# A change to a kernel

A Trainium2 kernel in raw Bass. Each change is traced through the code before it is run; then its result is given, and at the end why.

## The inputs

From the reference program:

~~~python
D_MODEL = 1024
BATCH = 1
SEQ = 512
DEPTH = 2
CHUNK = 64
N_META = 16
N_EVEN = (DEPTH + 1) // 2
N_ODD = DEPTH // 2
EPS = 1e-6
D_FF = 4 * D_MODEL
HG_HEADS = 4
HG_K = 128
HG_V = (D_MODEL // 2) // HG_HEADS
HG_KW = HG_HEADS * HG_K
HG_VW = HG_HEADS * HG_V
MLA_HEADS = 4
NOPE = 128
ROPE = 64
V_DIM = (D_MODEL // 2) // MLA_HEADS
QK_DIM = NOPE + ROPE
Q_RANK = 256
KV_RANK = 256
ROPE_THETA = 10000.0
Q_BLOCK = 128
IN_SPLITS = (HG_KW, 2 * HG_KW, 2 * HG_KW + HG_VW, 2 * HG_KW + 2 * HG_VW,
             2 * HG_KW + 2 * HG_VW + Q_RANK, 2 * HG_KW + 2 * HG_VW + Q_RANK + KV_RANK)
IN_COLS = 2 * HG_KW + 2 * HG_VW + Q_RANK + KV_RANK + ROPE
POOL_WINDOWS = (2, 4, 8, 16)
POOL_GROUPS = len(POOL_WINDOWS)
POOL_G = D_MODEL // POOL_GROUPS
DEPTH_2 = 1
N_MEM = 256
N_MIXERS = 3
MIXER_W = D_MODEL
GDN_DK = 128
GDN_DV = 128
GDN_HEADS = MIXER_W // GDN_DV
GDN_KW = GDN_HEADS * GDN_DK
GDN_VW = GDN_HEADS * GDN_DV
GDN_QKV = 2 * GDN_KW + GDN_VW
CONV_K = 4
ML_DQK = 64
def setup_inputs(seed=0):
    out = dict(first_inputs(seed))
    for name, value in second_inputs(seed + 1).items():
        if name != "x":
            out[name + "_2"] = value
    return out
def setup_inputs(seed=0):
    import zlib
    import numpy as np
    out = dict(_drawn_inputs(seed))
    spreads = {}
    factors = {'mlp_norm': 2.962,
     'hgrn_out_norm': 21.592,
     'mla_q_a_norm': 8.0,
     'mla_kv_a_norm': 8.0,
     'q_norm': 8.0,
     'k_norm': 8.0,
     'mem_norm_2': 26.268,
     'norm_pre_mix_2': 2.854,
     'norm_post_mix_2': 27.687,
     'norm_pre_ffn_2': 17.197,
     'norm_post_ffn_2': 37.112,
     'gdn_out_norm_2': 54.472,
     'pool_scale': 3.38}
    for name, (base, spread) in spreads.items():
        noise = np.random.default_rng([zlib.crc32(name.encode()), seed]).standard_normal(out[name].shape)
        drawn = base * np.exp(spread * noise) if base else spread * noise
        out[name] = __import__('jax').numpy.asarray(drawn.astype(out[name].dtype))
    for name, factor in factors.items():
        out[name] = (out[name] * factor).astype(out[name].dtype)
    return out
~~~

## The kernel

This version passes the check below. Parts that the changes do not touch are left out, as marked.

~~~python
import math
from contextlib import ExitStack
import concourse.bass as bass
import numpy as np
from concourse import mybir
F32 = mybir.dt.float32
LNEXP = "natural_log_exp_and_others"
FR = mybir.dt.float32r
U32 = mybir.dt.uint32
ALU = mybir.AluOpType
ACT = mybir.ActivationFunctionType
AXX = mybir.AxisListType.X
P = 128
D = 1024
KT = D // P
META = 16
SEQ = 512
L = META + SEQ
# ... lines 19 to 21 left out
HEADS = 4
NOPE, ROPE, RANK = 128, 64, 256
QK = NOPE + ROPE
# ... lines 25 to 27 left out
LEVELS = 7
MT = 4 * META
UNITS = HEADS * NCH
NMEM = 256
# ... lines 32 to 35 left out
SLOT = 8
NB = 4
BIG = -1.0e30
VEC = {}
_at = 0
for _n, _w in (("mix0", 8), ("mlp0", 8), ("mix1", 8), ("mlp1", 8), ("hg_out", 1), ("cq", 2), ("ckv", 2),
               ("qn", 1), ("qr", 1), ("kn", 1), ("kr", 1), ("pool", 8), ("mem", 8), ("pre_mix", 8), ("post_mix", 8),
               ("pre_ffn", 8), ("post_ffn", 8), ("gdn_out", 1), ("alog", 8), ("dtb", 8), ("conv", 24 * CONV)):
    VEC[_n] = _at
    _at += _w
NVEC = _at
FIRST = [("c%d" % x, 8) for x in range(4)] + [("kr", 4)] + [("z%d" % x, 8) for x in range(3)]
for _h in range(4):
    FIRST += [("qn%d" % _h, 2), ("qr%d" % _h, 1)]
FIRST += [("z3", 8), ("kn0", 2), ("kn1", 2), ("z4", 8), ("kn2", 2), ("kn3", 2)]
# ... lines 51 to 58 stand in the diff
    BLOCK0[_n], TILE0[_n] = _b, _t
# ... lines 60 to 69 stand in the diff
assert len(END_OF) == _t and END_OF[-1] == NBLOCKS
def last_tile(slot):
    return next(t for t, end in enumerate(END_OF) if end >= SLOT * (slot + 1))
ADDS = [7, 7, 6, 7, 6, 6, 0, 6]
SUMS = [1, 1, 1, 1, 1, 1, KT, 1]
# ... lines 75 to 78 left out
def tok(ap, n):
    if n == L:
        return ap.rearrange("p (h t) -> p h t", h=2)
    return ap[:, META:L] if n == SEQ and ap.shape[-1] == L else ap[:, 0:n]
def build(nc, xT, memT, W, vecs_d, masks_d, rope_d, gates_d, out):
    ctx = ExitStack()
    with ctx:
# ... lines 86 to 108 left out
        H = place("H", [P, KT, L], F32)
        u_at = base[0]
        scratch = u_at - NB * 2 * SLOT * P * 4 - KT * L * 4
        UH = place("UH", [P, KT, L], FR)
        UL = place("UL", [P, KT, L], FR)
        R = [place(f"R{c}", [P, L], F32) for c in range(2)]
# ... lines 115 to 117 left out
        vecs = place("vecs", [P, NVEC], F32)
        masks = place("masks", [P, LEVELS + 5, P], F32)
        zero = place("zero", [P, 1], F32)
        eps = place("eps", [P, 1], F32)
# ... lines 122 to 125 left out
        ones = masks[:, LEVELS + 2, :]
# ... lines 127 to 140 left out
        PP, PT, SR, RB = [PP0, PP1], [PT0, PT1], [SR0, SR1], [R[1], R2]
# ... lines 142 to 159 left out
        RL, SB, TD = [RL0, RL1], [SB0, SB1], [SB0, SB1]
        UX, W0, W1, DD0, DD1 = region(S0, ("UX", [P, KT, L], F32), ("W0", [P, 2, L], F32), ("W1", [P, 2, L], F32),
                                      ("DD0", [P, 2, L], F32), ("DD1", [P, 2, L], F32))
        DD = [DD0, DD1]
        END = (16512 + 212000) // 32 * 32
        KM, VMT = region(END - 8192, ("KM", [P, HEADS, NMEM], F32), ("VMT", [P, 2, 512], F32))
# ... lines 166 to 170 left out
        MEM, MSQ, MH, ML, RM, VM = region(
# ... lines 172 to 183 left out
        WU, PTD = region(scratch + 16384, ("WU", [P, 32, P], F32), ("PTD", [P, 32, P], F32))
# ... lines 185 to 187 left out
        KG = [KG0, KG1, KG2]
# ... lines 189 to 191 left out
        YG, RR, YT = [YG0, YG1], [RR0, RR1], [YT0, YT1]
# ... lines 193 to 211 left out
        GA, GS, GC = [GA0, GA1], [GS0, GS1], [GC0, GC1]
        ps = ctx.enter_context(nc.psum_tensor("ps", [P, 8, 512], F32))
# ... lines 214 to 218 left out
        tile_done = sem("tile_done")
        evac = [sem(f"evac{c}") for c in range(2)]
        consts_in, vecs_in, rope_in = sem("consts_in"), sem("vecs_in"), sem("rope_in")
        x_in = [sem(f"x_in{c}") for c in range(4)]
        zero_set = sem("zero_set")
        h_final, sq_done, sq_added = sem("h_final"), sem("sq_done"), sem("sq_added")
        sq_summed, r_ready = sem("sq_summed"), sem("r_ready")
        uh_done, u_done, r2_done = sem("uh_done"), sem("u_done"), sem("r2_done")
# ... lines 227 to 236 left out
        N = {n: sem(n) for n in ("mem_sq", "mem_sum", "mem_r", "mem_hi", "mem_lo", "mem_vt", "mem_vtc", "dd",
                                 "conv", "conv_silu", "ab", "ab_row", "ab_in", "ab_hi", "ab_lo", "ab_x", "ab_ln", "ab_g", "ab_exp",
                                 "l2_sq", "l2_sum", "l2_r", "l2_done", "ma_s", "ma_o",
                                 "ma_end", "om_hi", "om_lo", "y_t", "f_silu", "f_hh",
                                 "f_hid", "y_out")}
# ... lines 242 to 244 left out
        def psum(t, n, m=P):
            b = 2 * (t % 2)
            return ps[0:m, b:b + 2, 0:HALF] if n == L else ps[0:m, b, 0:n]
# ... lines 248 to 250 left out
        def evacuated(t):
            return evac[t % 2], t // 2 + 1 + FREE
# ... lines 253 to 255 left out
        def _(sp):
            sp.dma_start(H[:, 0:2, :], xT[:, 0:2, :]).then_inc(x_in[0], 16)
            sp.dma_start(vecs[:, :], vecs_d).then_inc(vecs_in, 16)
            sp.dma_start(raw[0][:, :, :], W[0]).then_inc(raw_in[0], 16)
            for c in range(1, 4):
                sp.dma_start(H[:, 2 * c:2 * c + 2, :], xT[:, 2 * c:2 * c + 2, :]).then_inc(x_in[c], 16)
# ... lines 262 to 275 left out
            gin, end = BLOCK0["gin"] // SLOT + NB, BLOCK0["wout2"] // SLOT + NB
# ... lines 277 to 280 left out
            sp.dma_start(spill, H[:, :, META:L]).then_inc(x_in[0], 16)
            for s in range(gin, end):
                refill(s, tile_done, TILE0["gin"] + s - gin + 1)
            sp.wait_ge(G["o"], 8)
            sp.dma_start(H[:, :, META:L], spill).then_inc(x_in[1], 16)
# ... lines 286 to 289 left out
            for k in range(KT):
                sp.wait_ge(N["y_out"], k + 1)
                sp.dma_start(out[:, k, :], H[:, k, META:L]).then_inc(out_done, 16)
            sp.wait_ge(out_done, 16 * KT)
        @block.gpsimd
        def _(pool):
            pool.memset(zero[:, :], 0.0).then_inc(zero_set, 1)
            pool.memset(eps[:, :], EPS).then_inc(zero_set, 1)
            pool.wait_ge(zero_set, 2)
            pool.wait_ge(N["ab_in"], 16)
            pool.tensor_tensor(ABH[:, :, :], ABW[:, :, :], zero[:, 0:1].rearrange("p (a b) -> p a b", a=1
                               ).to_broadcast([P, KT, 16]), ALU.add).then_inc(N["ab_hi"], 1)
            pool.wait_ge(N["ab_hi"], 1)
            pool.tensor_tensor(ABL[:, :, :], ABW[:, :, :], ABH[:, :, :].bitcast(F32), ALU.subtract
                               ).then_inc(N["ab_lo"], 1)
            for y in range(2 * HEADS):
# ... lines 306 to 311 stand in the diff
            pool.drain()
            pool.memset(XI[:, :, :].rearrange("p a b -> p (a b)")[:, 0:1024:33], 1.0).then_inc(G["clear"], 1)
            pool.wait_ge(tile_done, TILE0["wout2"])
            for p in range(2):
                for t in (T32, T64, A64, A32):
                    last = pool.memset(t[p][:, :, :], 0.0)
                last.then_inc(G["clear"], 1)
            pool.wait_ge(x_in[1], 32)
            for e in range(KT):
                pool.wait_ge(N["y_t"], e + 1)
                he = H[:, e, META:L]
                pool.tensor_tensor(he, he, GT[e % 2][:, META:L], ALU.add).then_inc(h_final, 1)
        @block.tensor
        def _(pe):
            class Stream:
                pos, tile, slots, tiles = 0, 0, 0, 0
            st = Stream()
            def take():
                s, b = st.pos // SLOT, st.pos % SLOT
                if b == 0:
                    pe.wait_ge(w_lo, s + 1 + st.slots)
                st.pos += 1
                gin = BLOCK0["gin"] <= st.pos - 1 < BLOCK0["wout2"]
# ... lines 335 to 348 left out
            def tile(ks, n, xh, xl, m=P, before=None, mid=None):
                t = st.tile
                pe.wait_ge(evac[t % 2], t // 2 + FREE + st.tiles // 2)
                dst = psum(t, n, m)
                for k in range(ks):
                    if before:
                        before(k)
                    wh, wl = take()
                    if n == L:
                        a, b = tok(xh(k), n), tok(xl(k), n)
                        for h in range(2):
                            mm = passes(dst[:, h, :], wh[:, 0:m], wl[:, 0:m], a[:, h, :], b[:, h, :], k == 0,
                                        k == ks - 1)
                    else:
                        mm = passes(dst, wh[:, 0:m], wl[:, 0:m], tok(xh(k), n), tok(xl(k), n), k == 0, k == ks - 1)
                    if mid and k == ks // 2 - 1:
                        mid()
                mm.then_inc(tile_done, 1)
                st.tile += 1
            def split_input(m):
                return lambda k: pe.wait_ge(u_done, 8 * (m - (m > 5)) + k + 1)
            def norm_sum(m):
                def ones_product(x, start, stop):
                    if m >= 3:
                        return pe.matmul(ps[:, 4, :], ones, x[:, META:L], start=start, stop=stop)
                    for h in range(2):
                        mm = pe.matmul(ps[:, 4 + h, 0:HALF], ones, x[:, h * HALF:(h + 1) * HALF], start=start, stop=stop)
                    return mm
                pe.wait_ge(sq_added, sum(ADDS[:m + 1]))
                mm = ones_product(total(m), True, ADDS[m] == KT - 1)
                if ADDS[m] < KT - 1:
                    pe.wait_ge(sq_done, KT * (m + 1))
                    mm = ones_product(SQ[1], False, True)
                mm.then_inc(sq_summed, 1)
            def norm_part(m, k):
                pe.wait_ge(sq_done, KT * m + k + 1)
                pe.matmul(ps[:, 4, :], ones, SQ[k % 2][:, META:L], start=k == 0, stop=k == KT - 1
                          ).then_inc(sq_summed, 1)
            def u(k):
# ... lines 388 to 393 stand in the diff
                        tile(KT, n, u, ul, before=split_input(m - 1) if j == 0 else None)
                    for e in range(8):
                        def hid_wait(f):
                            if e == 0:
                                pe.wait_ge(hid_done, 32 * layer + 8 * q + f + 1)
# ... lines 399 to 404 stand in the diff
            def columns(ap, c):
                return ap[:, c * P:(c + 1) * P]
            def hgrn_logs_turned(h):
                if h == 0:
                    pe.wait_ge(X["d"], 1)
# ... lines 410 to 416 left out
            def hgrn_decays(h, half):
# ... lines 418 to 426 left out
                mm.then_inc(X["D"], 1)
            def hgrn_sums(h):
# ... lines 429 to 432 left out
                mm.then_inc(X["D"], 1)
# ... lines 434 to 459 left out
            def hgrn_states(h):
# ... lines 461 to 463 left out
                mm.then_inc(X["st"], 1)
# ... lines 465 to 708 left out
            for c in (3, 4):
                pe.wait_ge(*evacuated(FT["vt%d" % c]))
# ... lines 711 to 719 left out
            for x in (14, 15):
                pe.wait_ge(*evacuated(FT["z%d" % x]))
# ... lines 722 to 727 left out
                    if e == 0 and k == HEADS:
                        pe.wait_ge(MX["dve"], 6)
                    if e == 0 and k >= HEADS:
                        pe.wait_ge(X["end"], k - HEADS + 1)
                return hook
# ... lines 733 to 752 stand in the diff
            mm.then_inc(N["mem_vt"], 1)
            mlp(4, SEQ, 1)
            pe.wait_ge(N["mem_vtc"], 1)
            pe.wait_ge(N["ab_lo"], 1)
            for k in range(KT):
                split_input(4)(k)
                mm = passes(ps[0:16, 7, :], ABH[:, k, :], ABL[:, k, :], tok(u(k), SEQ), tok(ul(k), SEQ), k == 0,
                            k == KT - 1)
            mm.then_inc(N["ab"], 1)
            norm_sum(4)
# ... lines 763 to 767 left out
            def gate_sums():
                pe.wait_ge(N["ab_g"], 1)
                pe.matmul(ps[:, 7, 128:160], upper, AB[:, 0, :], start=True, stop=True)
                pe.matmul(ps[:, 7, 160:192], ones, AB[:, 0, :], start=True, stop=True).then_inc(N["ab"], 1)
# ... lines 772 to 781 left out
            def head_norm(y, bank):
# ... lines 783 to 793 left out
                pe.matmul(ps[:, bank, :], ones, SQ[y % 2][:, META:L], start=True, stop=True).then_inc(N["l2_sum"], 1)
# ... lines 795 to 1048 left out
        def _(act):
# ... lines 1050 to 1071 left out
            def hi(m, k, vec):
                g = vecs[:, VEC[vec] + k:VEC[vec] + k + 1]
                c = META if m >= 3 else 0
                act.activation(UH[:, k, c:L], H[:, k, c:L], ACT.Copy, scale=g).then_inc(uh_done, 1)
            class Head:
                slot = 0
            def weights_hi(t, tiles=0, slots=0, to=None):
                to = to or min(END_OF[t] // SLOT + NB, NSLOTS)
                while Head.slot < to:
                    s = Head.slot
                    act.wait_ge(raw_in[s % NB], slots * (16 // NB) + 16 * (s // NB + 1))
                    if s >= NB:
                        act.wait_ge(tile_done, last_tile(s - NB) + 1 + tiles)
                    act.activation(whi[s % NB][:, :, :], raw[s % NB][:, :, :], ACT.Copy).then_inc(w_hi, 1)
                    Head.slot += 1
# ... lines 1087 to 1107 left out
            def c_rstd(x):
                r = (R2, R[1])[x]
                act.wait_ge(M["sum"], 2 * x + 2)
                act.activation(tok(r[:, :], L), ps[:, 4 + 2 * x:6 + 2 * x, 0:HALF], ACT.Ln, bias=eps[:, 0:1],
                               scale=1.0 / RANK)
# ... lines 1113 to 1181 left out
            def exps(x):
# ... lines 1183 to 1187 left out
                act.activation(PP[x % 2][0:n, 0:nk], flat[0:n, 2048:2048 + nk], ACT.Exp, bias=stat[0:n, j:j + 1],
                               scale=QK ** -0.5, accum_out=stat[0:n, 8 + j:9 + j]).then_inc(M["exp"], 1)
            def copies(x):
# ... lines 1191 to 1195 left out
                last = act.activation(PT[x % 2][0:META, 0, 0:n], flat[0:META, 3584 + P:3584 + P + n], ACT.Copy)
                if j:
                    last = act.activation(PT[x % 2][:, 1:j + 1, :].rearrange("p c v -> p (c v)"),
# ... lines 1199 to 1282 left out
            def mla_hi(h):
                act.activation(UH[:, 4 + h, :], QN[:, h, :], ACT.Copy).then_inc(M["oh"], 1)
# ... lines 1285 to 1289 left out
            act.activation(LMH[:, :], ps[0:MT, 6, 0:P], ACT.Copy).then_inc(MX["act"], 1)
# ... lines 1291 to 1294 left out
            act.activation(XM[:, :, :].rearrange("p l t -> p (l t)"), ps[:, 6, 0:5 * MT], ACT.Exp).then_inc(MX["act"], 1)
# ... lines 1296 to 1299 left out
            for h in range(HEADS):
                hgrn_exp_keys(h)
                if h == 1:
# ... lines 1303 to 1305 left out
                    act.activation(MSQR[:, :], MSQR[:, :], ACT.Exp, scale=-0.5).then_inc(MX["act"], 1)
# ... lines 1307 to 1312 left out
                else:
                    meta_done(4)
                    act.activation(KDTZ[:, :, :].rearrange("p h k -> p (h k)"), ps[0:MT, 6, :], ACT.Copy).then_inc(MX["act"], 1)
# ... lines 1316 to 1323 left out
                else:
                    meta_done(5)
                    act.activation(SM[:, :, :].rearrange("p h k -> p (h k)"), ps[:, 6, :], ACT.Copy).then_inc(MX["act"], 1)
# ... lines 1327 to 1335 left out
                if h == 0:
                    meta_done(6)
                    act.activation(MSQR[:, :], ps[:, 7, 0:MT], ACT.Square).then_inc(MX["act"], 1)
# ... lines 1339 to 1341 left out
            act.wait_ge(X["end"], HEADS)
            act.dma_start(MEM[:, :, :], memT).then_inc(x_in[3], 16)
            for e in range(KT):
                weights_hi(TILE0["wout"] + e)
            for t in (6, 7):
# ... lines 1347 to 1352 stand in the diff
                def quarter(i, last, first=False):
                    q, base = i + FQ * layer, i * 16 + b
                    for j in range(8):
                        act.wait_ge(tile_done, base + j + 1)
                        if not (first and layer == 0 and j < 2):
                            act.wait_ge(relu2_done, 8 * q + j - 1)
                        r = tok(RL[j % 2][:, :], n)
                        act.activation(r, psum(odd + j, n), ACT.Relu).then_inc(evac[(odd + j) % 2], 1)
                        act.wait_ge(evac[(odd + j) % 2], i * 8 + (b + j) // 2 + 1 + FREE)
                        act.activation(tok(HH[:, j, :], n), r, ACT.Square).then_inc(hh_done, 1)
# ... lines 1363 to 1370 stand in the diff
                            act.wait_ge(h_final, 8 * layer + e + 1)
                            if m != 2:
                                hi(m, e, {4: "pre_mix"}[m])
                            square(m, e, H[:, e, :])
                first = Head.slot
                quarter(0, False, True)
                Head.slot = first
                with act.Fori(1, FQ - 1) as i:
                    quarter(i, False)
                Head.slot = first
                quarter(FQ - 1, True)
# ... lines 1382 to 1410 stand in the diff
            act.wait_ge(N["ab_x"], 1)
            act.activation(AB[:, 3:5, :], AB[:, 1:3, :], ACT.Abs)
            act.drain()
            act.activation(AB[:, 3:5, :], AB[:, 3:5, :], ACT.Exp, scale=-1.0)
            act.drain()
            act.activation(AB[:, 5, 0:8], vecs[:, VEC["alog"]:VEC["alog"] + 8], ACT.Exp)
            act.activation(AB[:, 3:5, :], AB[:, 3:5, :], ACT.Ln, bias=1.0).then_inc(N["ab_ln"], 1)
# ... lines 1418 to 1420 left out
            def gin_hi(j):
                weights_hi(0, to=min(BLOCK0["gin"] // SLOT + j + NB, BLOCK0["wout2"] // SLOT))
            def head_square(y):
# ... lines 1424 to 1428 left out
                act.activation(SQ[y % 2][:, META:L], QKV[:, x, :], ACT.Square).then_inc(N["l2_sq"], 1)
            def head_rstd(y, bank, to):
# ... lines 1431 to 1434 left out
                act.activation(a, a, ACT.Exp, scale=-0.5).then_inc(N["l2_r"], 1)
# ... lines 1436 to 1443 left out
            def decay(j):
                act.wait_ge(G["gb"], j + 1)
                if j == 0:
                    act.wait_ge(x_in[0], 32)
                for x in range(4):
                    n = 4 * j + x
                    last = act.activation(PTD[:, n, :], ps[:, 6 + j % 2, x * P:(x + 1) * P], ACT.Exp,
                                          bias=SCAL[:, 3, n:n + 1])
                last.then_inc(G["dec"], 1)
# ... lines 1453 to 1459 left out
            act.activation(SCAL[:, 5, :], ps[:, 7, 160:192], ACT.Exp).then_inc(N["ab_exp"], 1)
# ... lines 1461 to 1511 left out
            def exps(h):
# ... lines 1513 to 1515 left out
                for c in range(4):
                    last = act.activation(am_p[h % 2][:, c, :],
                                          ps[:, 2 * (h % 2) + c // 2, NMEM * (c % 2):NMEM * (c % 2 + 1)], ACT.Exp,
                                          bias=am_s[h % 2][:, c:c + 1], scale=P ** -0.5,
# ... lines 1520 to 1524 left out
            def memory_out(h):
                act.wait_ge(N["ma_o"], h + 1)
                act.activation(ZQ[:, 8 + h, :], ps[:, 4, :], ACT.Copy).then_inc(N["ma_end"], 1)
            def keys_out(j, bank):
                c, g = j // 2, j % 2
                act.wait_ge(G["kt"], j + 1)
                for x in range(4):
                    n = 4 * j + x
                    last = act.activation(KG[c][:, 4 * g + x, :], ps[:, bank, x * P:(x + 1) * P], ACT.Copy,
                                          scale=SCAL[:, 4, n:n + 1])
# ... lines 1535 to 1537 left out
            def base(c):
# ... lines 1539 to 1544 left out
                for t, q, to in ((T32, 0, 0), (T32, 2, 32), (T64, 0, 0), (T64, 1, 32)):
                    a = 32 * q
                    last = act.activation(t[p][a:a + 32, :, to:to + 32], pairs(TDG[a:a + 32, :, :], c), ACT.Copy)
# ... lines 1548 to 1550 left out
            def memory_hi(h):
                act.activation(OMH[:, h, :], ZQ[:, 8 + h, :], ACT.Copy).then_inc(N["om_hi"], 1)
# ... lines 1553 to 1592 left out
            def queries_out(c, g):
                act.wait_ge(G["qs"], 2 * (c - 1) + g + 1)
                act.wait_ge(G["on"], 2 * (c - 1) + g + 1)
                for x in range(4):
                    n = 8 * c + 4 * g + x
                    last = act.activation(QS[g][:, x, :], ps[:, 5 + 2 * g, x * P:(x + 1) * P], ACT.Copy,
                                          scale=SCAL[:, 2, n:n + 1])
# ... lines 1600 to 1671 left out
        def _(dve):
            for first in from_one:
                dve.sem_inc(first, FREE)
            def lo(m, k, vec):
                g = vecs[:, VEC[vec] + k:VEC[vec] + k + 1]
                dve.wait_ge(uh_done, 8 * (m - (m > 5)) + k + 1)
                c = META if m >= 3 else 0
                dve.scalar_tensor_tensor(UL[:, k, c:L], H[:, k, c:L], g, UH[:, k, c:L].bitcast(F32), ALU.mult,
                                         ALU.subtract).then_inc(u_done, 1)
# ... lines 1681 to 1692 left out
            def weights_lo(t, tiles=0, slots=0, to=None):
                to = to or min(END_OF[t] // SLOT + NB - 1, NSLOTS)
                while Rest.slot < to:
                    s = Rest.slot
                    dve.wait_ge(w_hi, s + 1 + slots)
                    gin = isinstance(slots, int) and BLOCK0["gin"] <= (s + slots) * SLOT < BLOCK0["wout2"]
                    dve.tensor_tensor((rlo if gin else wlo)[s % NB][:, :, :], raw[s % NB][:, :, :], whi[s % NB][:, :, :].bitcast(F32),
                                      ALU.subtract).then_inc(w_lo, 1)
                    Rest.slot += 1
# ... lines 1702 to 1858 left out
            def hgrn_state(h):
# ... lines 1860 to 1863 left out
                for c in range(3):
                    dve.drain()
                    last = dve.scalar_tensor_tensor(S[:, c, :], S[:, c - 1, :] if c else SM[:, h, :], GL[:, c:c + 1],
# ... lines 1867 to 1893 left out
            def meta_weigh():
# ... lines 1895 to 1901 left out
                for h in range(HEADS):
                    a, b = slice(MT * h + META * h, MT * h + META * h + META), slice(META * h, META * h + META)
                    last = dve.tensor_tensor(z[:, a], XM[:, 4, b], KMC[:, b], ALU.mult)
                last.then_inc(MX["dve"], 1)
            def meta_keep():
# ... lines 1907 to 1909 left out
                for x in range(4):
                    dve.drain()
                    last = dve.copy_predicated(AMM[:, :], level[0:MT, 3 + x, 0:MT].bitcast(U32),
# ... lines 1913 to 1925 left out
            for a, x in ((LMC, LF), (VMC, ZH[:, 12:16, :]), (QMC, ZH[:, 0:4, :]), (KMC, ZH[:, 8:12, :])):
                last = dve.tensor_copy(by_head4(a[:, :]), x[:, :, 0:META])
            last.then_inc(MX["dve"], 1)
# ... lines 1929 to 1931 left out
            dve.tensor_tensor(LML[:, :], ps[0:MT, 6, 0:P], LMH[:, :].bitcast(F32), ALU.subtract).then_inc(MX["dve"], 1)
# ... lines 1933 to 1975 left out
            hgrn_lo(HEADS - 1)
            for e in range(KT):
                t = TILE0["wout"] + e
                dve.wait_ge(tile_done, t + 1)
                dve.tensor_tensor(tok(H[:, e, :], L), psum(t, L), tok(H[:, e, :], L), ALU.add).then_inc(evac[t % 2], 1)
# ... lines 1981 to 1986 stand in the diff
                    dve.wait_ge(r_ready, m)
                    dve.tensor_tensor(tok(R2[:, :], n), tok(r, n), tok(r, n), ALU.mult)
                    dve.drain()
                b = TILE0["mlp%d" % layer]
                def quarter(i, last, early=False):
                    q, base = i + FQ * layer, i * 16 + b
                    for j in range(8):
                        dve.wait_ge(evac[(b + j) % 2], i * 8 + (b + j) // 2 + 1 + FREE)
                        a, x = tok(RL[j % 2][:, :], n), tok(SB[j % 2][:, :], n)
                        dve.tensor_tensor(x, a, a, ALU.mult).then_inc(relu2_done, 1)
                        weights_lo(b + j, i * 16, i * 16)
                        dve.drain()
                        dve.wait_ge(hh_done, 8 * q + j + 1)
                        dve.tensor_tensor(tok(HL[:, j, :], n), x, tok(HH[:, j, :], n).bitcast(F32), ALU.subtract
# ... lines 2001 to 2006 stand in the diff
                        dve.wait_ge(tile_done, base + 8 + e + 1)
                        a, he = tok(TD[e % 2][:, :], n), tok(H[:, e, :], n)
                        dve.tensor_tensor(a, psum(b + e, n), tok(R2[:, :], n), ALU.mult
                                          ).then_inc(evac[(b + e) % 2], 1)
                        weights_lo(b + 8 + e, i * 16, i * 16)
                        dve.drain()
                        x = dve.tensor_tensor(he, he, a, ALU.add)
                        if last:
                            x.then_inc(h_final, 1)
                            if split and e:
                                lo(*split(e - 1))
# ... lines 2018 to 2022 left out
                with dve.Fori(1, FQ - 1) as i:
                    quarter(i, False)
                Rest.slot = first
                quarter(FQ - 1, True)
                Rest.slot = first + 16 * FQ
# ... lines 2028 to 2079 stand in the diff
            dve.wait_ge(r_ready, 5)
            dve.drain()
            dve.wait_ge(N["ab"], 1)
            dve.tensor_tensor(R2[0:16, META:L], ps[0:16, 7, :], R[0][0:16, META:L], ALU.mult).then_inc(N["ab_row"], 1)
            dve.wait_ge(N["ab"], 2)
            dve.tensor_copy(AB[:, 1:3, :].rearrange("p a (c h) -> p a c h", c=4),
# ... lines 2086 to 2089 left out
            def each_chunk(ap):
                return ap.rearrange("p (c h) -> p c h", c=1).to_broadcast([P, 4, 8])
            dve.tensor_tensor(by_chunk(AB[:, 1, :]), by_chunk(AB[:, 1, :]),
                              each_chunk(vecs[:, VEC["dtb"]:VEC["dtb"] + 8]), ALU.add).then_inc(N["ab_x"], 1)
# ... lines 2094 to 2114 left out
            for j in range(24):
                t, c = TILE0["gin"] + j, GIN_ORDER[j]
                dve.wait_ge(tile_done, t + 1)
                xp, ca = XP[j % 2], CA[j % 2]
                dve.tensor_tensor(xp[:, 3:3 + SEQ], psum(t, SEQ), R[0][:, META:L], ALU.mult).then_inc(evac[t % 2], 1)
# ... lines 2120 to 2123 left out
                for n in range(CONV - 1, -1, -1):
# ... lines 2125 to 2128 left out
                    else:
                        dve.drain()
                        last = dve.scalar_tensor_tensor(ca[:, :], xp[:, n:n + SEQ], tap, ca[:, :], ALU.mult, ALU.add)
                last.then_inc(N["conv"], 1)
                if j == 1:
# ... lines 2134 to 2138 left out
                    dve.tensor_tensor(SCAL[:, 4, :], ps[:, 7, 160:192], SCAL[:, 3, :], ALU.add).then_inc(N["ab_x"], 1)
# ... lines 2140 to 2221 left out
            def memory_lo(h):
                dve.wait_ge(N["om_hi"], h + 1)
                dve.tensor_tensor(OML[:, h, :], ZQ[:, 8 + h, :], OMH[:, h, :].bitcast(F32), ALU.subtract
                                  ).then_inc(N["om_lo"], 1)
# ... lines 2226 to 2254 left out
            def residual(c, g):
                dve.wait_ge(G["ks"], 2 * (c - 1) + g + 1)
                for x in range(4):
                    n = 8 * c + 4 * g + x
                    last = dve.scalar_tensor_tensor(RR[g][:, x, :], ps[:, 4 + 2 * g, x * P:(x + 1) * P], SCAL[:, 1, n:n + 1],
                                                    QKV[:, 16 + 4 * g + x, c * P:(c + 1) * P], ALU.mult, ALU.add)
                last.then_inc(G["r"], 1)
            def state(c, g):
                dve.wait_ge(G["kv"], 2 * c + g + 1)
                if c == 0:
                    last = dve.tensor_copy(ST8[:, 4 * g:4 * g + 4, :], by_head(4 + 2 * g))
                for x in range(4 * (c > 0)):
                    n = 8 * c + 4 * g + x
                    a = ST8[:, 4 * g + x, :]
                    last = dve.scalar_tensor_tensor(a, a, SCAL[:, 5, n:n + 1], ps[:, 4 + 2 * g, x * P:(x + 1) * P], ALU.mult,
# ... lines 2270 to 2291 left out
                dve.tensor_tensor(YL[a], YG[g][:, :, :], YH[a].bitcast(F32), ALU.subtract).then_inc(G["lo"], 1)
# ... lines 2293 to 2380 left out
            for e in range(KT):
                g = VEC["post_ffn"] + e
                x, he = GA[e % 2][:, META:L], H[:, e, META:L]
# ... lines 2384 to 2386 left out
                dve.tensor_tensor(he, he, x, ALU.add).then_inc(N["y_out"], 1)
# ... lines 2388 to 2410 left out
def pack(i):
    blocks = []
    def put(w, cols, kt=None):
        w = np.asarray(w)
        for c in cols:
            for k in range(w.shape[0] // P) if kt is None else kt:
                b = np.zeros((P, P), np.float32)
                part = w[k * P:(k + 1) * P, c:c + P]
                b[:, 0:part.shape[1]] = part
                blocks.append(b)
# ... lines 2421 to 2430 left out
    for name, _ in FIRST:
# ... lines 2432 to 2438 left out
        elif name[:2] == "qn":
            put(wq, [x * QK])
        elif name[:2] == "qr":
            halves(wq, x * QK + NOPE, ROPE)
        elif name[:2] == "kn":
            put(wkv, [2 * P * x])
        elif name == "vt4":
            for k in range(2):
                put(wkv, [2 * P * h + P for h in range(HEADS)], [k])
    put(i["w_out"][0], [P * j for j in range(8)], [4, 5, 6, 7, 0, 1, 2, 3])
    def mlp(layer):
        for q in range(FQ):
# ... lines 2451 to 2459 stand in the diff
    for j in range(8):
        put(i["w_out_2"][0], [P * j], [8, 9, 10, 11, 0, 1, 2, 3, 4, 5, 6, 7])
    for a in range(2):
        for j in range(11):
            put(i["w_ffn_in_2"][0], [P * (11 * a + j), P * (FF2 + 11 * a + j)])
        put(i["w_ffn_out_2"][0], [P * e for e in range(8)], range(11 * a, 11 * a + 11))
    assert len(blocks) == NBLOCKS, (len(blocks), NBLOCKS)
# ... lines 2467 to 2471 left out
def vectors(i):
    v = np.zeros((P, NVEC), np.float32)
    def put(name, a):
        a = np.asarray(a)
        a = a.reshape(-1, P).T
        v[:, VEC[name]:VEC[name] + a.shape[1]] = a
# ... lines 2478 to 2508 left out
~~~

## The check

Each version is built for the chip and then run in the instruction-level simulator with its race detector on. The run must end, and the outputs must be finite and agree with the reference within bounds. A version can fail by a data race, a semaphore race, a deadlock, NaN or inf, wrong values, a read of memory that it has not written, or a refusal by the build. The simulator fills memory that was never written with NaN and refuses most reads of bytes that still belong to an earlier tile.

## Change 1, to the kernel above

~~~diff
--- before.py
+++ after.py
@@ -51,8 +51,9 @@
 FIRST += [("vt%d" % x, 8 * (x == 4)) for x in range(5)] + [("z%d" % x, 8) for x in range(5, 16)]
 FT = {n: t for t, (n, _) in enumerate(FIRST)}
 STAGES = (("first", sum(k for _, k in FIRST), len(FIRST)), ("wout", 64, 8), ("mlp0", 512, 64),
-          ("memkv", 64, 8), ("pool", 16, 8), ("mlp1", 512, 64), ("gin", 288, 36), ("wout2", 96, 8),
+          ("mem", 80, 16), ("mlp1", 512, 64), ("gin", 288, 36), ("wout2", 96, 8),
           ("ffn", 528, 60))
+MEM_ORDER = ["m0", "m1", "m2", "m3", "m4", "p0", "p1", "m5", "p2", "p3", "m6", "p4", "p5", "m7", "p6", "p7"]
 BLOCK0, TILE0 = {}, {}
 _b = _t = 0
 for _n, _w, _k in STAGES:
@@ -60,10 +61,11 @@
     _b += _w
     _t += _k
 NBLOCKS = _b
+MEM_TILE = {n: TILE0["mem"] + x for x, n in enumerate(MEM_ORDER)}
 NSLOTS = _b // SLOT
 assert NSLOTS * SLOT == _b and NSLOTS % NB == 0
 def tile_ends():
-    sizes = [k for _, k in FIRST] + [8] * 8 + [8] * 64 + [8] * 8 + [2] * 8 + [8] * 64 + [8] * 36 + [12] * 8
+    sizes = [k for _, k in FIRST] + [8] * 8 + [8] * 64 + [8 if n[0] == "m" else 2 for n in MEM_ORDER] + [8] * 64 + [8] * 36 + [12] * 8
     sizes += ([8] * 22 + [11] * 8) * 2
     return np.cumsum(sizes).tolist()
 END_OF = tile_ends()
@@ -306,6 +308,16 @@
                 pool.wait_ge(M["q"], y + 1)
                 a = SQ[y % 2][0:ROPE, :]
                 pool.tensor_tensor(a, a, (SR[y % 2] if y < HEADS else KSQ)[:, :], ALU.add).then_inc(M["qa"], 1)
+            pool.wait_ge(x_in[3], 32)
+            pool.wait_ge(tile_done, TILE0["mlp0"] + 2)
+            pool.tensor_tensor(MSQ[:, :, :], MEM[:, :, :], MEM[:, :, :], ALU.mult)
+            for n in (4, 2, 1):
+                pool.drain()
+                last = pool.tensor_tensor(MSQ[:, 0:n, :], MSQ[:, 0:n, :], MSQ[:, n:2 * n, :], ALU.add)
+            last.then_inc(N["mem_sq"], 1)
+            pool.wait_ge(N["mem_r"], 1)
+            pool.tensor_tensor(MEM[:, :, :], MEM[:, :, :], RM[:, :].rearrange("p (a t) -> p a t", a=1
+                               ).to_broadcast([P, KT, NMEM]), ALU.mult).then_inc(N["mem_sq"], 1)
             pool.wait_ge(N["conv"], 24)
             pool.wait_ge(N["conv_silu"], 24 + FREE)
             pool.memset(XI[:, :, :], 0.0)
@@ -388,6 +400,9 @@
                 return UH[:, k, :]
             def ul(k):
                 return UL[:, k, :]
+            def memory_sum():
+                pe.wait_ge(N["mem_sq"], 1)
+                pe.matmul(ps[:, 6, 0:NMEM], ones, MSQ[:, 0, :], start=True, stop=True).then_inc(N["mem_sum"], 1)
             def mlp(m, n, layer):
                 def quarter(q, first=False):
                     for j in range(8):
@@ -399,6 +414,8 @@
                         tile(8, n, lambda f: HH[:, f, :], lambda f: HL[:, f, :], before=hid_wait)
                         if first and e == 0:
                             norm_sum(m - 1)
+                            if layer == 0:
+                                memory_sum()
                 quarter(0, True)
                 loop(FQ - 2, 128, 16, lambda i: quarter(i + 1))
                 quarter(FQ - 1)
@@ -733,20 +750,20 @@
             for e in range(KT):
                 tile(KT, L, lambda k: u((k + HEADS) % KT), lambda k: ul((k + HEADS) % KT), before=mixed(e))
             mlp(2, L, 0)
-            norm_sum(2)
-            pe.wait_ge(N["mem_sq"], 1)
-            for k in range(KT):
-                mm = pe.matmul(ps[:, 6, 0:NMEM], ones, MSQ[:, k, :], start=k == 0, stop=k == KT - 1)
-            mm.then_inc(N["mem_sum"], 1)
             pe.wait_ge(N["mem_lo"], KT)
-            for j in range(2 * HEADS):
-                tile(KT, NMEM, lambda k: MH[:, k, :], lambda k: ML[:, k, :])
-            for e in range(KT):
-                g = 2 * (e // 2)
-                pe.wait_ge(u_done, 16 + g + 2)
-                tile(2, SEQ, lambda k: UH[:, g + k, :], lambda k: UL[:, g + k, :])
-            pe.wait_ge(*evacuated(TILE0["memkv"] + 6))
-            pe.wait_ge(*evacuated(TILE0["memkv"] + 7))
+            for name in MEM_ORDER:
+                e = int(name[1])
+                assert st.tile == MEM_TILE[name]
+                if name[0] == "m":
+                    tile(KT, NMEM, lambda k: MH[:, k, :], lambda k: ML[:, k, :])
+                    if e == 0:
+                        norm_sum(2)
+                else:
+                    g = 2 * (e // 2)
+                    pe.wait_ge(u_done, 16 + g + 2)
+                    tile(2, SEQ, lambda k: UH[:, g + k, :], lambda k: UL[:, g + k, :])
+            pe.wait_ge(*evacuated(MEM_TILE["m6"]))
+            pe.wait_ge(*evacuated(MEM_TILE["m7"]))
             for x in range(2):
                 for h in range(HEADS):
                     mm = pe.transpose(ps[:, 6 + x, h * P:(h + 1) * P], VM[:, h, x * P:(x + 1) * P], ident)
@@ -1347,6 +1364,15 @@
                 act.wait_ge(*evacuated(TILE0["wout"] + t))
             for e in range(KT):
                 hi(1, e, "mlp0")
+            def memory_rstd():
+                act.wait_ge(N["mem_sum"], 1)
+                act.activation(RM[:, :], ps[:, 6, 0:NMEM], ACT.Ln, bias=eps[:, 0:1], scale=1.0 / D)
+                act.drain()
+                act.activation(RM[:, :], RM[:, :], ACT.Exp, scale=-0.5).then_inc(N["mem_r"], 1)
+            def memory_hi(k):
+                g = VEC["mem"] + k
+                act.wait_ge(N["mem_sq"], 2)
+                act.activation(MH[:, k, :], MEM[:, k, :], ACT.Copy, scale=vecs[:, g:g + 1]).then_inc(N["mem_hi"], 1)
             def mlp(layer, n, m):
                 odd = TILE0["mlp%d" % layer] % 2
                 b = TILE0["mlp%d" % layer]
@@ -1363,8 +1389,12 @@
                         weights_hi(b + j, i * 16, i * 16)
                         if first:
                             square(m - 1, j, H[:, j, :])
+                        if last and layer == 0:
+                            memory_hi(j)
                     if first:
                         rstd(m - 1)
+                        if layer == 0:
+                            memory_rstd()
                     for e in range(8):
                         weights_hi(b + 8 + e, i * 16, i * 16)
                         if last:
@@ -1382,29 +1412,42 @@
                 Head.slot = first + 16 * FQ
                 rstd(m)
             mlp(0, L, 2)
-            act.wait_ge(x_in[3], 32)
-            act.activation(MSQ[:, :, :], MEM[:, :, :], ACT.Square).then_inc(N["mem_sq"], 1)
-            for k in range(KT):
-                g = VEC["mem"] + k
-                act.activation(MH[:, k, :], MEM[:, k, :], ACT.Copy, scale=vecs[:, g:g + 1]).then_inc(N["mem_hi"], 1)
-            act.wait_ge(N["mem_sum"], 1)
-            act.activation(RM[:, :], ps[:, 6, 0:NMEM], ACT.Ln, bias=eps[:, 0:1], scale=1.0 / D)
-            act.drain()
-            act.activation(RM[:, :], RM[:, :], ACT.Exp, scale=-0.5).then_inc(N["mem_r"], 1)
-            for g in range(4):
+            def memory_out(x):
+                t = MEM_TILE["m%d" % x]
+                act.wait_ge(tile_done, t + 1)
+                act.activation(KM[:, x, :] if x < HEADS else VM[:, x - HEADS, :], psum(t, NMEM), ACT.Copy
+                               ).then_inc(evac[t % 2], 1)
+                weights_hi(t)
+            def pooled_hi(g):
                 act.wait_ge(N["dd"], g + 1)
                 for c in range(2):
-                    act.activation(UH[:, 2 * g + c, META:L], DD[g % 2][:, c, META:L], ACT.Copy).then_inc(uh_done, 1)
-                for t in (2 * g, 2 * g + 1):
-                    weights_hi(TILE0["memkv"] + t)
-            for e in range(KT):
-                t = TILE0["pool"] + e
-                weights_hi(t)
-                if e % 2:
-                    act.wait_ge(*evacuated(t - 1))
-                    act.wait_ge(*evacuated(t))
-                    for x in (e - 1, e):
-                        hi(3, x, "mlp1")
+                    v = VEC["mix1"] + 2 * g + c
+                    act.activation(UH[:, 2 * g + c, META:L], DD[g % 2][:, c, META:L], ACT.Copy, scale=vecs[:, v:v + 1]
+                                   ).then_inc(uh_done, 1)
+                if g:
+                    weights_hi(MEM_TILE["p%d" % (2 * g - 1)])
+            def input_hi(g):
+                for e in (2 * g, 2 * g + 1):
+                    act.wait_ge(*evacuated(MEM_TILE["p%d" % e]))
+                for e in (2 * g, 2 * g + 1):
+                    hi(3, e, "mlp1")
+            memory_out(0)
+            memory_out(1)
+            memory_out(2)
+            pooled_hi(0)
+            memory_out(3)
+            memory_out(4)
+            pooled_hi(1)
+            memory_out(5)
+            pooled_hi(2)
+            memory_out(6)
+            pooled_hi(3)
+            input_hi(0)
+            input_hi(1)
+            memory_out(7)
+            input_hi(2)
+            weights_hi(MEM_TILE["p7"])
+            input_hi(3)
             act.wait_ge(N["mem_vt"], 1)
             act.activation(VMT[:, :, :], ps[:, 6:8, :], ACT.Copy).then_inc(N["mem_vtc"], 1)
             mlp(1, SEQ, 4)
@@ -1981,6 +2024,11 @@
                 weights_lo(t)
             for e in range(KT):
                 lo(1, e, "mlp0")
+            def memory_lo(k):
+                g = VEC["mem"] + k
+                dve.wait_ge(N["mem_hi"], k + 1)
+                dve.scalar_tensor_tensor(ML[:, k, :], MEM[:, k, :], vecs[:, g:g + 1], MH[:, k, :].bitcast(F32), ALU.mult,
+                                         ALU.subtract).then_inc(N["mem_lo"], 1)
             def mlp(layer, n, m, split):
                 def square_rstd():
                     r = R[(m - 1) % 2][:, :]
@@ -2001,6 +2049,8 @@
                                           ).then_inc(hid_done, 1)
                         if early:
                             added(m - 1, j)
+                        if last and layer == 0:
+                            memory_lo(j)
                     if early:
                         square_rstd()
                     for e in range(8):
@@ -2028,52 +2078,61 @@
                 if split:
                     lo(*split(7))
             mlp(0, L, 2, None)
-            for k in range(KT):
-                g = VEC["mem"] + k
-                dve.wait_ge(N["mem_hi"], k + 1)
-                dve.scalar_tensor_tensor(ML[:, k, :], MEM[:, k, :], vecs[:, g:g + 1], MH[:, k, :].bitcast(F32), ALU.mult,
-                                         ALU.subtract).then_inc(N["mem_lo"], 1)
-            dve.wait_ge(r_ready, 3)
-            for k in range(KT):
-                g = VEC["mix1"] + k
-                dve.scalar_tensor_tensor(UX[:, k, :], H[:, k, :], vecs[:, g:g + 1], R[0][:, :], ALU.mult, ALU.mult)
-            dve.wait_ge(N["mem_r"], 1)
-            def pool_lo(g):
-                for c in range(2):
-                    k = 2 * g + c
-                    dve.wait_ge(uh_done, 16 + k + 1)
-                    dve.tensor_tensor(UL[:, k, META:L], DD[g % 2][:, c, META:L], UH[:, k, META:L].bitcast(F32),
-                                      ALU.subtract).then_inc(u_done, 1)
-            for g in range(4):
-                cur, a, s_ = UX[:, 2 * g:2 * g + 2, :], 0, 1
-                for x in range(g + 1):
-                    nxt = (W0, W1)[x % 2]
+            def pool_diff(g):
+                x = UX[:, 2 * g:2 * g + 2, :]
+                dve.tensor_tensor(x, H[:, 2 * g:2 * g + 2, :], R[0][:, :].rearrange("p (a t) -> p a t", a=1
+                                  ).to_broadcast([P, 2, L]), ALU.mult)
+                cur, a, s_ = x, 0, 1
+                for n in range(g + 1):
+                    nxt = (W0, W1)[n % 2]
                     a += s_
                     dve.drain()
                     dve.tensor_tensor(nxt[:, :, a:L], cur[:, :, a:L], cur[:, :, a - s_:L - s_], ALU.add)
                     cur, s_ = nxt, 2 * s_
                 dve.drain()
-                dve.scalar_tensor_tensor(DD[g % 2][:, :, META:L], cur[:, :, META:L], 1.0 / s_,
-                                         UX[:, 2 * g:2 * g + 2, META:L], ALU.mult, ALU.subtract).then_inc(N["dd"], 1)
-                for x in (2 * g, 2 * g + 1):
-                    t = TILE0["memkv"] + x
-                    d = KM[:, x, :] if x < HEADS else VM[:, x - HEADS, :]
+                dve.scalar_tensor_tensor(DD[g % 2][:, :, META:L], cur[:, :, META:L], 1.0 / s_, x[:, :, META:L],
+                                         ALU.mult, ALU.subtract).then_inc(N["dd"], 1)
+            def pool_lo(g):
+                for c in range(2):
+                    k = 2 * g + c
+                    v = VEC["mix1"] + k
+                    dve.wait_ge(uh_done, 16 + k + 1)
+                    dve.scalar_tensor_tensor(UL[:, k, META:L], DD[g % 2][:, c, META:L], vecs[:, v:v + 1],
+                                             UH[:, k, META:L].bitcast(F32), ALU.mult, ALU.subtract).then_inc(u_done, 1)
+            def pool_out(g):
+                for e in (2 * g, 2 * g + 1):
+                    t, v = MEM_TILE["p%d" % e], VEC["pool"] + e
                     dve.wait_ge(tile_done, t + 1)
-                    dve.tensor_tensor(d, psum(t, NMEM), RM[:, :], ALU.mult).then_inc(evac[t % 2], 1)
+                    he = tok(H[:, e, :], SEQ)
+                    dve.scalar_tensor_tensor(he, psum(t, SEQ), vecs[:, v:v + 1], he, ALU.mult, ALU.add
+                                             ).then_inc(evac[t % 2], 1)
                     weights_lo(t)
-                if g:
-                    pool_lo(g - 1)
+            def input_lo(g):
+                for e in (2 * g, 2 * g + 1):
+                    lo(3, e, "mlp1")
+            weights_lo(MEM_TILE["m0"])
+            dve.wait_ge(r_ready, 3)
+            pool_diff(0)
+            weights_lo(MEM_TILE["m2"])
+            pool_lo(0)
+            pool_diff(1)
+            weights_lo(MEM_TILE["m4"])
+            pool_lo(1)
+            pool_out(0)
+            pool_diff(2)
+            weights_lo(MEM_TILE["m5"])
+            pool_lo(2)
+            pool_out(1)
+            pool_diff(3)
+            weights_lo(MEM_TILE["m6"])
             pool_lo(3)
-            for e in range(KT):
-                t, g = TILE0["pool"] + e, VEC["pool"] + e
-                dve.wait_ge(tile_done, t + 1)
-                he = tok(H[:, e, :], SEQ)
-                dve.scalar_tensor_tensor(he, psum(t, SEQ), vecs[:, g:g + 1], he, ALU.mult, ALU.add
-                                         ).then_inc(evac[t % 2], 1)
-                weights_lo(t)
-                if e % 2:
-                    for x in (e - 1, e):
-                        lo(3, x, "mlp1")
+            input_lo(0)
+            pool_out(2)
+            input_lo(1)
+            weights_lo(MEM_TILE["m7"])
+            input_lo(2)
+            pool_out(3)
+            input_lo(3)
             mlp(1, SEQ, 4, lambda e: (4, e, "pre_mix"))
             for x in range(2):
                 dve.memset(XP[x][:, 0:CONV - 1], 0.0)
@@ -2451,9 +2510,12 @@
             put(i["w_mlp_up"][layer], [P * (8 * q + j) for j in range(8)])
             put(i["w_mlp_down"][layer], [P * e for e in range(8)], range(8 * q, 8 * q + 8))
     mlp(0)
-    put(i["w_mem_kv_2"][0], [P * j for j in range(8)])
-    for g in range(4):
-        put(i["pool_w"][0][g], [0, P])
+    for name in MEM_ORDER:
+        x = int(name[1])
+        if name[0] == "m":
+            put(i["w_mem_kv_2"][0], [P * x])
+        else:
+            put(i["pool_w"][0][x // 2], [P * (x % 2)])
     mlp(1)
     gin = i["gdn_w_in_2"][0]
     put(gin, [P * j for j in GIN_ORDER + list(range(24, 32))] + [4112 + P * j for j in range(4)])
~~~

### Trace

1. The diff, in order.
- STAGES: `memkv` (64 blocks, 8 tiles) and `pool` (16, 8) become `mem` (80, 16); `MEM_ORDER`, `MEM_TILE` and `tile_ends` follow.
- GpSimd: squares MEM into MSQ, folds it, later scales MEM by RM; semaphores x_in[3], tile_done, mem_sq, mem_r.
- PE: `memory_sum` into bank 6 in the first MLP quarter; 16 interleaved tiles; `norm_sum(2)` after m0; waits before the VM transposes.
- ACT: `memory_rstd` in quarter 0, `memory_hi` in the last quarter, then a new order of KM/VM copies, UH writes and weight splits.
- DVE: `memory_lo` in the last quarter; `pool_diff`, `pool_lo`, `pool_out`, `input_lo` over UX, W, DD, UL, H.
- `pack` follows MEM_ORDER.

2. Do the constants hold? FIRST sums to 32+4+24+12+24+8+88 = 192 blocks and 38 tiles. `mem` starts at block 768 (slot 96) and tile 110, and ends at block 848, tile 126, the totals of 64+16 and 8+8 before. Block ends relative to 768: m0..m4 8,16,24,32,40; p0 42, p1 44, m5 52, p2 54, p3 56, m6 64, p4 66, p5 68, m7 76, p6 78, p7 80. `pack` emits 8 blocks for an m and 2 for a p in this order. `gin` and all after it keep their numbers.

3. Does `assert st.tile == MEM_TILE[name]` hold after the loop? `loop` is left out. `take` compares `st.pos - 1` with `BLOCK0["gin"]` after two such loops, so positions there are absolute; tile counts passed alongside (128, 16) should be too. Nothing printed contradicts it.

4. Are the new names bound correctly? `memory_out(x)`, `memory_hi(k)` and `memory_lo(k)` are each redefined later in the same function. `mlp(0)` and the ordered calls run before those redefinitions, and `mlp(1)` skips the calls by `layer == 0`. This closes.

5. Memory statistics. GpSimd waits x_in[3] 32 (16 from SP, 16 from ACT), then tile_done, writes MSQ, drains before each fold (4, 2, 1), and raises mem_sq to 1. PE waits for 1 and writes bank 6. ACT waits mem_sum, writes RM by Ln, drains, Exp, mem_r 1. GpSimd then scales MEM, mem_sq 2; ACT `memory_hi` waits for 2; DVE waits mem_hi k+1; PE waits mem_lo 8. Each Q7 core works on its own 16 partitions, and these folds are along the free dimension, so the Trainium skill's GPSIMD page on core-crossing reads is not in play. No instruction here gives GpSimd a PSUM operand.

6. Can that chain close a cycle? PE blocks in quarter 0 after e=0 on mem_sq 1, which needs only the MEM load and tile mlp0+1. ACT already waits there for `norm_sum(1)`, issued just before `memory_sum`. GpSimd's wait for mem_r needs ACT and, through mem_sum, PE, and it comes after GpSimd has raised mem_sq to 1. No cycle. Bank 6 is outside the tile banks 0-3 and norm banks 4-5; its earlier readers on ACT and DVE precede the hid_done values PE waited for.

7. MSQ, RM, MH and ML are now written during mlp0, earlier than before. Could they share bytes with HH, HL, RL or SB? The `region` base of MEM and the placement of the MLP buffers are left out. This cannot be decided from the printed lines and remains a risk.

8. Weight slots, relative to 96. On entry hi holds 0-3 and lo 0-2. ACT: memory_out(0) slot 4, (1) 5, (2) 6, (3) 7, (4) 8, (5) 9 (last_tile of slot 5 is m5); pooled_hi(2) slot 10 (waits p3); memory_out(6) 11; (7) 12; p7 13. DVE: m0 slot 3; m2 4,5; m4 6,7; m5 8; p3 in pool_out(1) 9; m6 10; m7 11; p7 12. The raw buffer for slot s needs lo of s-4: slot 7 needs lo 3, slot 10 lo 6, slot 13 lo 9; each is issued without needing the ACT step that wants it. The SP refill waits are left out, but their slot totals are unchanged.

9. Interleaving against deadlock. First: m0, m1, m2 have lo 0-2. pool_diff(0) gives dd 1, ACT pooled_hi(0) gives uh_done 18, pool_lo(0) u_done 18. DVE weights_lo(m4) wants hi 7 from memory_out(3), which follows pooled_hi(0) and m3 (lo 3 ready). Middle: pool_lo(1) wants pooled_hi(1), behind memory_out(4), whose m4 has lo 4. pool_out(0) evacuates p0 and p1; m5 (index 7) needs index 5, p0. memory_out(5) evacuates m5; p3 (index 9) then runs; pooled_hi(2) waits p3, which needs u_done 20 and m5's evacuation, both done. Last: pool_lo(3) wants pooled_hi(3) after memory_out(6), m6 needs p2, evacuated in pool_out(1). m7 (13) needs p4 from pool_out(2), ahead of input_lo(2). p7 needs m7, copied before input_hi(2). pool_out(3) does not need input_hi(3). It ends without a cycle.

10. `norm_sum(2)` after m0: ACT `rstd(2)` waits for it before memory_out(0). m0 needs mem_lo 8 and lo slot 0, all made in the last quarter before `rstd(m)`. No cycle.

11. Is a count on evac ambiguous now that ACT and DVE both increment? Tile t starts only after t-2 is evacuated, so each parity has one outstanding tile. Parity 0 runs m0,m2,m4,p1,p2,m6,p5,p6; parity 1 m1,m3,p0,m5,p3,p4,m7,p7. The waits for m6 and m7 before the transposes therefore cover m4 and m5 also.

12. Overwrites. DD0 is rewritten by pool_diff(2) after pool_lo(0) waited uh_done 18, so ACT's read is over. UH[0:2] is rewritten by input_hi(0) after p0 and p1 are evacuated, which follows PE's reads and pool_lo(0). H[e] is changed by pool_out after pool_diff of the same group. uh_done and u_done are counted in order by one engine each: 16 + 8 pooled, then 24 + 8 for `lo(3, ...)`. PE's `16 + g + 2` reaches 24 at g = 6.

13. Vector hazards. Each pool_diff drains before each dependent step; DD reaches pool_lo only after N["dd"], ACT and uh_done. Window starts a are 1,3,7,15, all below META = 16, so every read is of written columns. `lo` reads H after uh_done, which follows evac from the H write. RM is broadcast as `zero` is.

14. Values. The per-column rstd now scales MEM before the product and `mix1` scales DD after a linear window sum; both commute exactly up to rounding. Copies to KM and VM no longer need RM.

15. Forecast: no failure follows from the printed lines. The riskiest new access is GpSimd's MSQ write with ACT's RM and MH writes during mlp0, closed on the printed side by `pool.wait_ge(x_in[3], 32)` and the mem_sq/mem_r chain, with the unseen aliasing the remaining doubt; a data race there would be the second choice.

Verdict before the run: it passes the check (chance of passing: 79 in 100).

### Result

The version passed the check. It also gave the right result on a Trainium2 chip.

## Why change 1 passed

A near version deadlocked:

~~~text
DeadlockException: Deadlock detected!
simulate(): machine quiescent with 27 timeline(s) still parked — deadlock:
  core 0 I-12048: parked on SemWait { wait: SyncWait { sync_type: semaphore, id: 106, ant_name: Some("tile_done"), wait_mode: sem_ge_imm, wait_value: Some(120), wait_reg: None }, receive_overhead_ns: 8 }
  core 0 I-14795: parked on SemWait { wait: SyncWait { sync_type: semaphore, id: 122, ant_name: Some("uh_done"), wait_mode: sem_ge_imm, wait_value: Some(21), wait_reg: None }, receive_overhead_ns: 7 }
[cut]
~~~

From that version to this one:

~~~diff
--- before.py
+++ after.py
@@ -1425,6 +1425,6 @@
                     act.activation(UH[:, 2 * g + c, META:L], DD[g % 2][:, c, META:L], ACT.Copy, scale=vecs[:, v:v + 1]
                                    ).then_inc(uh_done, 1)
-                for e in (2 * g, 2 * g + 1):
-                    weights_hi(MEM_TILE["p%d" % e])
+                if g:
+                    weights_hi(MEM_TILE["p%d" % (2 * g - 1)])
             def input_hi(g):
                 for e in (2 * g, 2 * g + 1):
@@ -1447,4 +1447,5 @@
             memory_out(7)
             input_hi(2)
+            weights_hi(MEM_TILE["p7"])
             input_hi(3)
             act.wait_ge(N["mem_vt"], 1)
~~~

The tightest place is the weight split on the scalar engine. `weights_hi` waits, through `last_tile(s - NB) + 1`, for the tile that frees a buffer. If that tile needs an evacuation later on the same queue, the queue stops. The rule comes from the code: PE's `tile` waits until the tile two earlier is evacuated.

The passing version keeps `if g:` with `weights_hi(MEM_TILE["p%d" % (2 * g - 1)])`. In `pooled_hi(1)`, p1 ends at 44, so the target is relative slot 8, already split by `memory_out(4)`. Slot 10, which waits for p3, is reached only in `pooled_hi(2)`, after `memory_out(5)` has evacuated m5.

The near version asked for p2 and p3 in `pooled_hi(1)`. p3 ends at 56, so slot 10 was wanted, and it waits for `tile_done` 120: tile 119, p3. p3 is index 9 and needs m5, index 7, evacuated by the later `memory_out(5)`. I-12048 is likely that wait. I-14795, on `uh_done` 21, is likely `pool_lo(2)` starved of `pooled_hi(2)`.

In the near text `pooled_hi(3)` also wanted slot 13, which waits for p7, before `memory_out(7)` had freed m7's bank (not run). The passing version puts `weights_hi(MEM_TILE["p7"])` after it.

The trace in hindsight. The forecast was right. Step 9 decided it, with the slot list of step 8: `memory_out(5) evacuates m5; p3 (index 9) then runs; pooled_hi(2) waits p3`, and `p7 needs m7, copied before input_hi(2)`. The near version breaks both orders. The recounted slots, parities and block ends agree. Step 7 left open whether MSQ, RM, MH and ML share bytes with MLP buffers; the passing run settles that doubt for the simulator, and the chip run gave the right result. Steps 3, 6, 8 and 10 leaned on left-out lines: `loop`, earlier readers of bank 6, the refill waits and `rstd`.

To carry over. When tiles are reordered under a weight prefetch that waits for earlier tiles, work out for each prefetch call which tile it waits for, and check that every evacuation this tile needs comes earlier on that engine or from another engine that is not waiting for it.
